# A change to a kernel

A Trainium2 kernel in Tile. Each change is traced through the code before it is run; then its result is given, and at the end why.

## The inputs

From the reference program:

~~~python
D_MODEL = 1024
BATCH = 1
SEQ = 256
DEPTH = 2
CHUNK = 64
GDN_HEADS = 8
GDN_DK = 128
GDN_DV = 128
GDN_CONV = 4
GDN_QK = GDN_HEADS * GDN_DK
GDN_V = GDN_HEADS * GDN_DV
GDN_IN = 2 * GDN_QK + 2 * GDN_V + 2 * GDN_HEADS
GDN_DT_MIN = 1e-3
GDN_DT_MAX = 1e-1
S5_GROUP = 16
S5_GROUPS = D_MODEL // S5_GROUP
S5_STATE = 64
S5_DT_MIN = 1e-3
S5_DT_MAX = 1e-1
D_FF = 11 * D_MODEL // 4
N_EXPERTS = 8
TOP_K = 2
D_FF_EXPERT = D_FF // 2
N_EVEN = (DEPTH + 1) // 2
N_ODD = DEPTH // 2
ALPHA = (2 * DEPTH) ** 0.25
BETA_INIT = (8 * DEPTH) ** -0.25
LN_EPS = 1e-5
NORM_EPS = 1e-6
DEPTH_2 = 1
PLE_DIM = 256
CONV_WIDTH = D_MODEL // 2
CONV_HEADS = 8
CONV_K = 3
SGU_WIDTH = D_MODEL // 2
SGU_HEADS = 8
SGU_HEAD_DIM = SGU_WIDTH // SGU_HEADS
CHUNK_2 = 128
MIX_WIDTH = CONV_WIDTH + SGU_WIDTH
IN_PROJ_WIDTH = 3 * CONV_WIDTH + 2 * SGU_WIDTH
N_GROUPS = 4
EXPERTS_PER_GROUP = 8
TOP_K_INNER = 2
D_EXPERT = D_MODEL // 2
EPS = 1e-6
_drawn_inputs = setup_inputs
def setup_inputs(seed=0):
    out = dict(first_inputs(seed))
    for name, value in second_inputs(seed + 1).items():
        if name != "x":
            out[name + "_2"] = value
    return out
def setup_inputs(seed=0):
    import zlib
    import numpy as np
    out = dict(_drawn_inputs(seed))
    spreads = {}
    factors = {'gdn_norm_g': 2.873,
     's5_lam_re': 8.0,
     's5_b_re': 3.083,
     's5_c_re': 3.142,
     'moe_b_router': 8.0,
     'g_sgu_2': 3.185,
     'b_group_2': 6.615,
     'b_router_2': 3.582,
     'g_ple_2': 7.891}
    for name, (base, spread) in spreads.items():
        noise = np.random.default_rng([zlib.crc32(name.encode()), seed]).standard_normal(out[name].shape)
        drawn = base * np.exp(spread * noise) if base else spread * noise
        out[name] = jnp.asarray(drawn.astype(out[name].dtype))
    for name, factor in factors.items():
        out[name] = (out[name] * factor).astype(out[name].dtype)
    return out
~~~

## The kernel

This version passes the check below. Parts that the changes do not touch are left out, as marked.

~~~python
import numpy as np
import concourse.bass as bass
import concourse.tile as tile
from concourse import mybir
from concourse.masks import make_identity
F32 = mybir.dt.float32
F32R = mybir.dt.float32r
U8 = mybir.dt.uint8
I32 = mybir.dt.int32
U32 = mybir.dt.uint32
AF = mybir.ActivationFunctionType
ALU = mybir.AluOpType
AX = mybir.AxisListType
PSUM = bass.MemoryType.PSUM
P = 128
D = 1024
NT = 2
KD = 8
# ... lines 19 to 22 left out
HB = 2
# ... lines 24 to 46 left out
class Pinned:
    def __init__(self, tc, engine):
        self.tc, self.engine = tc, engine
    def __getattr__(self, name):
        f = getattr(self.engine, name)
        return lambda *a, **k: self.tc.keep_in_program_order(f(*a, **k))
# ... lines 53 to 60 left out
class Net:
    def __init__(self, tc, es, ins):
# ... lines 63 to 65 left out
        self.rp = es.enter_context(tc.tile_pool(name="raw", bufs=NRAW))
        self.hp = es.enter_context(tc.tile_pool(name="split", bufs=HB))
        self.ps = es.enter_context(tc.tile_pool(name="psum", bufs=1, space=PSUM))
        self.sm = es.enter_context(tc.tile_pool(name="small", bufs=2))
# ... lines 70 to 75 left out
        self.ident = c.tile([P, P], F32, name="ident")
# ... lines 77 to 82 left out
        self.hp1 = es.enter_context(tc.tile_pool(name="split1", bufs=1))
# ... lines 84 to 107 left out
    def nm(self, s):
        self.uid += 1
        return f"{s}{self.uid}"
    def mm(self, bufs=4):
        return self.ps.tile([P, 512], F32, tag="mm", name=self.nm("mm"), bufs=bufs)
    def tr(self, bufs=2):
        return self.ps.tile([P, 512], F32, tag="tr", name=self.nm("tr"), bufs=bufs)
    def sp(self, bufs=2):
        return self.ps.tile([P, 512], F32, tag="sp", name=self.nm("sp"), bufs=bufs)
# ... lines 117 to 119 left out
        pool, bufs = self.raws[0]
# ... lines 121 to 124 left out
        return pool.tile([P, 2048], F32, tag="raw", name=self.nm("raw"), bufs=bufs)
    def load_any(self, ap, a, b):
        if self.raws[0][0] != "parts":
            return self.load(ap, a, b)
        self.raws = self.raws[1:] + self.raws[:1]
        h = a // 2
        v = [self.hp1.tile([P, 1024], F32, tag=n, name=self.nm("half")).rearrange("p (a b) -> p a b", a=h) for n in ("hi", "lo")]
        for x in range(2):
            self.nc.sync.dma_start(v[x], ap[:, x * h:(x + 1) * h])
        return Parts(*v, h)
    def load(self, ap, a, b):
        v = self.raw_tile()[:, : a * b].rearrange("p (a b) -> p a b", a=a)
        self.nc.sync.dma_start(v, ap)
        return v
    def split(self, v, a, b):
        n = a * b
        pool, bufs = self.splits[self.nsplit % len(self.splits)]
        self.nsplit += 1
        hi = pool.tile([P, 1024], F32R, tag="hi", name=self.nm("hi"), bufs=bufs)
        lo = pool.tile([P, 1024], F32R, tag="lo", name=self.nm("lo"), bufs=bufs)
# ... lines 145 to 167 left out
        t.matmul(ps, lh, wh, start=first, stop=False)
        t.matmul(ps, lh, wl, start=False, stop=False)
        self.product = t.matmul(ps, ll, wh, start=False, stop=last)
    def dense(self, xh, xl, w, k0, kn, n0, n, ps, first=True, last=True, then=None, lag=0):
        kc = 2048 // n
        k = 0
        late = []
        while k < kn:
            m = min(kc, kn - k)
            v = self.load(w[(k0 + k) * P:(k0 + k + m) * P, n0:n0 + n].rearrange("(k p) n -> p k n", p=P), m, n)
            g = max(1, 1024 // n)
            for j0 in range(0, m, g):
                js = range(j0, min(j0 + g, m))
                h, l = self.split(v[:, j0:j0 + len(js), :], len(js), n)
                self.tick()
                if then is not None and k + j0 > 0:
                    then()
                    then = None
                def go(b, js=js, k=k, j0=j0, h=h, l=l):
                    s = slice(b * P, (b + 1) * P)
                    for j in js:
                        self.mm3(ps[b][:, :n], xh[:, k0 + k + j, s], xl[:, k0 + k + j, s], h[:, j - j0, :], l[:, j - j0, :],
                                 first and k + j == 0, last and k + j == kn - 1)
                go(0)
                late.append(go)
                if len(late) > lag:
                    late.pop(0)(1)
            k += m
        for go in late:
            go(1)
    def to_T(self, xs, xh, xl, gain=None, kt=KD, view=None, pin=False):
        nc = self.nc
        T = Pinned(self.tc, nc.tensor) if pin else nc.tensor
        done = []
        for k in range(0, kt, 2):
            n = min(2, kt - k)
            ps = self.tr()
            for j in range(n):
                for b in range(NT):
                    T.transpose(ps[:, (j * 2 + b) * P:(j * 2 + b + 1) * P], xs[b][:, (k + j) * P:(k + j + 1) * P], self.ident)
            for j in range(n):
                sl = slice(k + j, k + j + 1)
                h, l = xh[:, sl, :], xl[:, sl, :]
                v = ps[:, j * 256:(j + 1) * 256]
                if view is not None:
                    h, l = view(h)[:, 0], view(l)[:, 0]
                    v = v.rearrange("p (b j s) -> p b j s", b=2, s=4)
                else:
                    h, l = h[:, 0], l[:, 0]
                if gain is None:
                    if view is None:
                        if j == 0:
                            m = slice(k, k + n)
                            a = ps[:, :n * 256].rearrange("p (a b) -> p a b", a=n)
                            c = nc.scalar.copy(xh[:, m, :], a)
                            d = nc.vector.tensor_tensor(out=xl[:, m, :], in0=a, in1=xh[:, m, :].bitcast(F32), op=ALU.subtract)
                            done.append((c, d))
                    else:
                        nc.scalar.copy(h, v)
                        nc.vector.tensor_tensor(out=l, in0=v, in1=h.bitcast(F32), op=ALU.subtract)
                else:
                    g = gain[:, sl]
                    nc.scalar.activation(h, v, AF.Copy, scale=g)
                    nc.vector.scalar_tensor_tensor(out=l, in0=v, scalar=g, in1=h.bitcast(F32), op0=ALU.mult, op1=ALU.subtract)
        return done
# ... lines 233 to 237 left out
    def sqrt_ahead(self):
        return Pinned(self.tc, self.nc.scalar).sqrt(self.sm.tile([P, 1], F32, tag="sqa", name=self.nm("sqa")), self.ones[:, 0:1])
    def bcast_row(self, pool, ap, n, tag, bufs=None):
# ... lines 241 to 245 left out
        V, A = nc.vector, nc.scalar
# ... lines 247 to 331 left out
    def gdn(self, pool, xs, outs):
        nc, i = self.nc, self.i
        V, A, T, G = nc.vector, nc.scalar, nc.tensor, nc.gpsimd
        H = 8
        w = i["gdn_w_in"]
        def t(shape, name, dt=F32, bufs=1):
            return pool.tile(shape, dt, tag=name, name=self.nm(name), bufs=bufs)
# ... lines 339 to 353 left out
        V.tensor_tensor(out=fi, in0=fi, in1=pi, op=ALU.bitwise_xor)
# ... lines 355 to 360 left out
        V.tensor_tensor(out=i2, in0=self.ident[:40, 0:8], in1=self.ident[:40, 32:40], op=ALU.add)
# ... lines 362 to 377 left out
        V.tensor_scalar(out=bt, in0=bt, scalar1=1.0, scalar2=None, op0=ALU.add)
# ... lines 379 to 381 left out
        V.tensor_scalar(out=y[s8], in0=pba[s8, :256], scalar1=dtb[s8], scalar2=None, op0=ALU.add)
        V.scalar_tensor_tensor(out=ay[s8], in0=y[s8], scalar=-1.0, in1=y[s8], op0=ALU.mult, op1=ALU.max)
        A.activation(ay[s8], ay[s8], AF.Exp, scale=-1.0)
        Pinned(self.tc, A).activation(ea[s8], alog[s8], AF.Exp)
        A.activation(ay[s8], ay[s8], AF.Ln, bias=1.0)
        V.scalar_tensor_tensor(out=gr[s8], in0=y[s8], scalar=0.0, in1=ay[s8], op0=ALU.max, op1=ALU.add)
        V.tensor_scalar(out=gr[s8], in0=gr[s8], scalar1=ea[s8], scalar2=-1.0, op0=ALU.mult, op1=ALU.mult)
# ... lines 389 to 404 left out
        V.tensor_tensor(out=rw[s8], in0=p0[0:8, :256], in1=rw[0:8].bitcast(F32), op=ALU.subtract)
# ... lines 406 to 446 left out
        E = t([P, H, 384], "E"); LT = t([P, H, 384], "LT")
        B = t([P, 16, 16], "B"); X = t([P, 2, 16, 16], "X"); tp = t([P, 16, 16], "tp")
        DD = t([P, 2, 16, P], "DD")
# ... lines 450 to 466 left out
        for n in range(2):
# ... lines 468 to 473 left out
            for h in range(4 * n, 4 * n + 4):
                pl = self.sp()
# ... lines 476 to 526 left out
        for n in range(2):
            conv4(512 * n, lambda j: qT[:, 4 * n + j, :])
            sumsq(qT, n, ssq)
            for h in range(4 * n, 4 * n + 4):
                pl = self.tr()
# ... lines 532 to 553 left out
        for n in range(2):
            po = [self.mm() for _ in range(NT)]
# ... lines 556 to 574 left out
        oT = t([P, 2, KD, 256], "DD", F32R)
        oh, ol = oT[:, 0], oT[:, 1]
        for n in range(2):
            po = pos[n]
# ... lines 579 to 609 left out
    def proj(self, h, l, kt, w, part, end):
# ... lines 611 to 618 left out
    def ffn(self, pool, xh, xl, xs, outs):
        nc, i = self.nc, self.i
        F = 2816
        def t(shape, name, dt=F32, bufs=1):
            return pool.tile(shape, dt, tag=name, name=self.nm(name), bufs=bufs)
        hh = t([P, F // P, 256], "hh", F32R); hl = t([P, F // P, 256], "hl", F32R)
        for n0 in range(0, F, 512):
            n = min(512, F - n0)
            pa = [self.mm() for _ in range(NT)]
# ... lines 628 to 648 left out
        V, A, G = Pinned(self.tc, nc.vector), Pinned(self.tc, nc.scalar), nc.gpsimd
# ... lines 650 to 660 left out
        V.tensor_scalar(out=k, in0=th, scalar1=0.15915494309189535, scalar2=M, op0=ALU.mult, op1=ALU.add)
        V.tensor_scalar(out=k, in0=k, scalar1=-M, scalar2=None, op0=ALU.add)
        for z in (6.28125, 1.9350051879882812e-03, 3.0199159819567e-07):
            V.scalar_tensor_tensor(out=th, in0=k, scalar=-z, in1=th, op0=ALU.mult, op1=ALU.add)
        V.tensor_scalar(out=th, in0=th, scalar1=3.1415925, scalar2=-3.1415925, op0=ALU.min, op1=ALU.max)
# ... lines 666 to 669 left out
        A.activation(cm, th, AF.Sin, scale=0.5)
        yield
        A.activation(th2, x, AF.Tanh, scale=0.5)
        yield
        V.scalar_tensor_tensor(out=cm, in0=cm, scalar=-2.0, in1=cm, op0=ALU.mult, op1=ALU.mult)
        V.tensor_scalar(out=em, in0=th2, scalar1=-1.0, scalar2=1.0, op0=ALU.mult, op1=ALU.add)
        V.reciprocal(em, em)
        V.scalar_tensor_tensor(out=em, in0=th2, scalar=2.0, in1=em, op0=ALU.mult, op1=ALU.mult)
        ar, ai, a1 = v("ar"), v("ai"), v("a1")
        V.scalar_tensor_tensor(out=ai, in0=em, scalar=1.0, in1=sn, op0=ALU.add, op1=ALU.mult)
        V.scalar_tensor_tensor(out=a1, in0=em, scalar=1.0, in1=cm, op0=ALU.add, op1=ALU.mult)
# ... lines 681 to 698 left out
    def s5_prep(self, pool, dram, keep, half, res):
        nc, i = self.nc, self.i
        V, A, T, G = (Pinned(self.tc, e) for e in (nc.vector, nc.scalar, nc.tensor, nc.gpsimd))
        dq, st = nc.sync.dma_start, nc.gpsimd.dma_start
        def t(shape, name, dt=F32, bufs=1):
            return pool.tile(shape, dt, tag=name, name=self.nm(name), bufs=bufs)
# ... lines 705 to 746 left out
        V.tensor_scalar(out=ri_, in0=ri_, scalar1=4, scalar2=1, op0=ALU.logical_shift_right, op1=ALU.bitwise_and)
        V.tensor_copy(rx[:, 1:2], ri_)
        V.tensor_scalar(out=rx[:, 0:1], in0=rx[:, 1:2], scalar1=-1.0, scalar2=1.0, op0=ALU.mult, op1=ALU.add)
        zt = self.zt().rearrange("p a b -> p (a b)")
        def inputs():
            bt = t([P, 4, 64], "bt")
            two = [zt[:, c:c + 512].rearrange("p (a r b) -> p a r b", a=4, r=2) for c in (0, 1024)]
            def load(q):
                Wq = t([P, 4, 2, 64], "Wq", bufs=2); bq = t([P, 2, 4, 64], "bq", bufs=2)
                for x in range(2):
                    h = slice(64 * x, 64 * x + 64)
                    dq(Wq[h].rearrange("p a r b -> p (a r b)"), src[4 * x:4 * x + 4, 512 * q:512 * q + 512].unsqueeze(1).to_broadcast([4, 16, 512]))
                    dq(bq[h].rearrange("p r a b -> p (r a b)"), i["s5_b1"][:, q].unsqueeze(0).to_broadcast([2, 32, 512]))
                return Wq, bq
# ... lines 761 to 797 left out
        def outputs():
            for q in range(4):
                o8 = slice(8 * q, 8 * q + 8)
                C = t([P, 2, 8, 4, 16], "C", bufs=2); ct = t([P, 8, 16], "ct"); o = t([P, 8, 16], "bo"); Wp = t([P, 2, 8, 2, 16], "Wp")
# ... lines 802 to 866 left out
    def s5(self, pool, tabs, xh, xl):
        nc, i = self.nc, self.i
        V, A, T, G = nc.vector, nc.scalar, nc.tensor, nc.gpsimd
        m4, rx, dB, dT, dC, dR = tabs
        def t(shape, name, dt=F32, bufs=1):
            return pool.tile(shape, dt, tag=name, name=self.nm(name), bufs=bufs)
# ... lines 873 to 925 left out
        def outputs(q, tb, S):
            B, Tc, Cb, R, cf = tb
            py = self.mm()
# ... lines 929 to 972 left out
    def s5_glu(self, pool, hh, hl, wr, br, xs, outs):
        nc, i = self.nc, self.i
        V, A, T, G = nc.vector, nc.scalar, nc.tensor, nc.gpsimd
        def t(shape, name, dt=F32, bufs=1):
            return pool.tile(shape, dt, tag=name, name=self.nm(name), bufs=bufs)
# ... lines 978 to 982 left out
        def turn():
            behind(self.tc, self.sqrt_ahead(), xT.pop())
            xT.append(self.raw_tile().rearrange("p (k c) -> p k c", k=KD))
            for k in (0, 2, 4):
                self.to_rows(rows, xT[0], k)
            xT.append(self.tr())
            self.logits(xT[0], wg, 8, xT[1], range(LK))
# ... lines 990 to 1005 left out
        nc, T, G = self.nc, self.nc.tensor, self.nc.gpsimd
# ... lines 1007 to 1023 left out
    def to_T32(self, xs, xT, gain, bias=None, ks=range(0, KD, 2), banks=()):
# ... lines 1025 to 1040 left out
    def logits(self, xT, w, m, pl=None, ks=range(KD)):
        pl = self.sp() if pl is None else pl
# ... lines 1043 to 1050 left out
        V = self.nc.vector
# ... lines 1052 to 1057 left out
        V.tensor_tensor(out=oh, in0=self.iota[:, :8].unsqueeze(1).to_broadcast([P, 4, 8]),
                        in1=fi.rearrange("p b k -> p (b k)").unsqueeze(2).to_broadcast([P, 4, 8]), op=ALU.is_equal)
        o = oh.rearrange("p (b k) e -> p b k e", b=NT)
        self.last = V.tensor_tensor(out=sel, in0=o[:, :, 0], in1=o[:, :, 1], op=ALU.add)
        def weigh(gates, scale=None, first=None):
# ... lines 1063 to 1074 left out
    def slots(self, t, sel, E, slot, cmax, last=None, between=lambda last: None):
        nc = self.nc
        V, T = nc.vector, nc.tensor
        ps = self.sp()
# ... lines 1079 to 1082 left out
        V.scalar_tensor_tensor(out=slot.rearrange("p b e -> p (b e)"), in0=ps[:, :2 * E], scalar=1.0,
                               in1=sel.rearrange("p b e -> p (b e)"), op0=ALU.add, op1=ALU.mult)
        V.tensor_scalar(out=slot, in0=slot, scalar1=-1.0, scalar2=None, op0=ALU.add)
# ... lines 1086 to 1089 left out
        V.tensor_reduce(out=mx, in_=pc[0:1, 0:E], axis=AX.X, op=ALU.max)
        V.tensor_copy(cmax, mx)
    def onehot(self, out, slot, iota, E, C, base=0):
# ... lines 1093 to 1109 left out
    def halves(self, src, hi, lo):
        self.nc.scalar.copy(hi, src)
        self.nc.vector.tensor_tensor(out=lo, in0=src, in1=hi.bitcast(F32), op=ALU.subtract)
    def overflow(self, cmax, cap, E, F, halves, slot, gates, w1, w3, w2, acc, bases, tile, gain, bias=None):
        tc, nc = self.tc, self.nc
        V, A, T = nc.vector, nc.scalar, nc.tensor
# ... lines 1116 to 1118 left out
        with tc.If(cnt > cap):
            for base in bases:
                with tc.For_i(0, E, 1) as e:
# ... lines 1122 to 1138 left out
                    po = self.sp()
                    oT = tile("oT", 256)
# ... lines 1141 to 1143 left out
                    hT = []
                    for n0 in range(0, F, NW):
                        n = min(NW, F - n0)
                        pa, pb = self.mm(), self.mm()
# ... lines 1148 to 1161 left out
                    for x in range(2):
                        y = tile(f"y{x}", NW)
                        c = slice(x * NW, (x + 1) * NW)
                        py = self.mm()
# ... lines 1166 to 1170 left out
                        for b in range(NT):
                            pz = self.mm()
# ... lines 1173 to 1175 left out
        def tile(name, n):
            tag, size, bufs = tags[name]
            return (self.hp if tag in ("hi", "lo") else self.hp1 if tag in ("hi1", "lo1") else pool).tile([P, size], F32, tag=tag.rstrip("1"), name=self.nm(tag), bufs=bufs)[:, :n]
        return tile
    def moe1(self, pool, zt, finish, routing, xs, outs):
        nc, i = self.nc, self.i
        V, A, T, G = nc.vector, nc.scalar, nc.tensor, nc.gpsimd
        E, F, C, GE = 8, 1408, 96, 4
        w1, w3, w2 = i["moe_w1"], i["moe_w3"], i["moe_w2"]
        def t(shape, name, dt=F32, bufs=1):
            return pool.tile(shape, dt, tag=name, name=self.nm(name), bufs=bufs)
        r = self.rtile
        gain, bias = self.lnc[:, 2], self.lnc[:, 6]
        slot = r([P, NT, E], "slot"); gates = r([P, NT, E], "gates"); cmax = r([1, 1], "cmax", I32)
        lg = r([P, NT, E], "lg"); sel = r([P, NT, E], "sel")
        wg, c, xT, pl = routing
# ... lines 1192 to 1199 left out
        def mid(mean, rstd, row):
            for b in range(NT):
                V.scalar_tensor_tensor(out=lg[:, b], in0=c[:, 0], scalar=mean[:, b], in1=pl[:, b * E:(b + 1) * E], op0=ALU.mult, op1=ALU.add)
# ... lines 1203 to 1208 left out
        A.copy(zh[:, 1], zt[:, 1])
        G.tensor_tensor(out=zl[:, 1], in0=zt[:, 1], in1=zh[:, 1].bitcast(F32), op=ALU.subtract)
        c0 = A.copy(zh[:, 0], zt[:, 0])
        state = {}
        def gather(e):
            OH = t([P, NT, GE, C], "OH", F32R, 2)
            v0, v = (self.onehot(OH[:, b], slot[:, b, e:e + GE], self.iota, GE, C) for b in range(NT))
            if e == 0:
                behind(self.tc, V.tensor_tensor(out=zl[:, 0], in0=zt[:, 0], in1=zh[:, 0].bitcast(F32), op=ALU.subtract), v)
            xg = t([P, KD * GE * C], "xg", F32, 2).rearrange("p (k n) -> p k n", k=KD)
            for k in range(KD):
                pg = self.sp()[:, :GE * C]
                n = 0
                for src in (zh, zl):
                    for b in range(NT):
                        T.matmul(pg, src[:, b, k * P:(k + 1) * P], OH[:, b].rearrange("p e c -> p (e c)"), start=n == 0, stop=n == 3)
                        n += 1
                if k % 2:
                    A.activation(xg[:, k], pg, AF.Identity, scale=gain[:, k:k + 1], bias=bias[:, k:k + 1])
                else:
                    V.tensor_scalar(out=xg[:, k], in0=pg, scalar1=gain[:, k:k + 1], scalar2=bias[:, k:k + 1], op0=ALU.mult, op1=ALU.add)
                yield OH, xg.rearrange("p k (e c) -> p k e c", e=GE)
        def up(e, r, then=lambda k: None):
            xg = state["g"][1][:, :, e % GE]
            n, kc, c0 = ((512, 2, 0), (192, 4, 1024))[r]
            pg, pu, pt = (self.mm() for _ in range(3))
            def cols(v, k, x):
                return v[:, k, n * x:n * x + n] if r == 0 else v[:, k].rearrange("p (j x c) -> p x j c", x=2, c=64)[:, x]
            def to(p, lo, m):
                return p[lo:lo + m, :n] if r == 0 else p[lo:lo + m, :n].rearrange("p (j c) -> p j c", c=64)
            for k0 in range(0, KD, kc):
                v = [self.load(w[e, k0 * P:(k0 + kc) * P, c0:c0 + 2 * n].rearrange("(k p) n -> p k n", p=P), kc, 2 * n) for w in (w1, w3)]
                for z, p in ((0, pg), (1, pu)):
                    for k in range(kc):
                        for x in range(2):
                            T.matmul(to(p, 64 * x, 64), xg[:, k0 + k, 0:64], cols(v[z], k, x), start=k0 + k == 0, stop=k0 + k == KD - 1)
                for k in range(kc):
                    for z in range(2):
                        for x in range(2):
                            T.matmul(to(pt, 64 * z + 32 * x, 32), xg[:, k0 + k, 64:96], cols(v[z], k, x), start=k0 + k == 0, stop=k0 + k == KD - 1)
                then(k0 // kc)
            s, s2 = ((self.ph, self.hp1)[r].tile([P, 1024], F32, tag=x, name=self.nm("s"))[:, :n] for x in ("hi", "lo"))
            A.activation(s, pg[:, :n], AF.Silu)
            V.tensor_tensor(out=s, in0=s, in1=pu[:, :n], op=ALU.mult)
            A.activation(s2[64:128], pt[0:64, :n], AF.Silu)
            V.tensor_tensor(out=s2[64:128], in0=s2[64:128], in1=pt[64:128, :n], op=ALU.mult)
            state["s", r] = s, s2
        def turn(e, r):
            s, s2 = state.pop(("s", r))
            if r == 0:
                state["hT"] = t([P, 11, C], "hT", F32, 2)
            hT = state["hT"]
            pt, p2 = self.tr(), self.tr()
            m, js = ((P, 4), (64, 3))[r]
            for j in range(js):
                T.transpose(pt[:m, j * P:(j + 1) * P], s[:, j * m:(j + 1) * m], self.ident)
            for j in range(js):
                T.transpose(p2[:m, j * 64:(j + 1) * 64], s2[64:128, j * m:(j + 1) * m], self.ident[64:128, 64:128])
            for x in range(2):
                h = hT[:, 4 * x:4 * x + 4] if r == 0 else hT[64 * x:64 * x + 64, 8:11]
                copy = V.tensor_copy if x else A.copy
                copy(h[:, :, 0:64], pt[:m, :js * P].rearrange("p (j x c) -> p x j c", x=2, c=64)[:, x])
                copy(h[:, :, 64:96], p2[:m, :js * 64].rearrange("p (j x c) -> p x j c", x=2, c=32)[:, x])
        def down(e, then=lambda q: None):
            hT = state["hT"]
            ps = [self.mm()[:, :256] for _ in range(3)]
            for q in range(0, 11, 2):
                m = min(2, 11 - q)
                v = self.load(w2[e, q * P:(q + m) * P, :].rearrange("(k p) n -> p k n", p=P), m, D)
                for n in range(3):
                    for f in range(m):
                        for u in range(4):
                            c, x = (u, n) if u < 3 else (n, 3)
                            T.matmul(ps[n][32 * u:32 * u + 32], hT[:, q + f, 32 * c:32 * c + 32], v[:, f, 256 * x:256 * x + 256],
                                     start=q + f == 0, stop=q + f == 10)
                then(q // 2)
            yh, yl = (self.hp.tile([P, 4, 256], F32R, tag=x, name=self.nm("y")) for x in ("hi", "lo"))
            for n in range(3):
                self.halves(ps[n], yh[:, n], yl[:, n])
                for y in (yh, yl):
                    G.tensor_copy(y[32 * n:32 * n + 32, 3], y[96:128, n])
            po = self.tr()
            oT = t([P, 256], "oT", F32R, 2)
            for b in range(NT):
                T.transpose(po[:C, b * P:(b + 1) * P], state["g"][0][:, b, e % GE, :].bitcast(F32), self.ident)
            A.copy(oT[:C], po[:C, :256])
            state["y"] = yh, yl, oT
        def spread(e):
            yh, yl, oT = state.pop("y")
            for x in range(2):
                for b in range(NT):
                    pz = self.sp()
                    for n, y in enumerate((yh, yl)):
                        T.matmul(pz, oT[:C, b * P:(b + 1) * P], y[:C, 2 * x:2 * x + 2].rearrange("p a c -> p (a c)"), start=n == 0, stop=n == 1)
                    a = acc[b][:, 512 * x:512 * x + 512]
                    V.scalar_tensor_tensor(out=a, in0=pz, scalar=gates[:, b, e:e + 1], in1=a, op0=ALU.mult, op1=ALU.add)
        for state["g"] in gather(0):
            pass
        weigh(gates, first=c0)
        tags = {"col": ("col", 4, 1), "oh": ("hi", 1024, HB), "xg": ("hi", 1024, HB), "y0": ("hi", 1024, HB), "y1": ("hi", 1024, HB),
                "oT": ("oT", 256, 2), "s": ("lo1", 1024, 1), "wt": ("hT", 11 * C, 2), "h0": ("lo", 1024, HB), "h1": ("lo", 1024, HB), "h2": ("hi1", 1024, 1)}
        self.overflow(cmax, C, E, F, (zh, zl), slot, gates, w1, w3, w2, [past[:, b] for b in range(NT)], [C, C + P], self.scratch(pool, tags), gain, bias)
        apply()
        for e in range(E):
            up(e, 0, lambda k, e=e: spread(e - 1) if k == 2 and e > 0 else None)
# ... lines 1314 to 1318 left out
            up(e, 1, lambda k, e=e: turn(e, 0) if k == 0 else None)
            ahead, got = iter(gather(e + 1) if e % GE == GE - 1 and e + 1 < E else ()), []
            def then(q, e=e):
                if q == 1:
                    turn(e, 1)
                for _ in range(2 if q else 0):
                    got.extend(x for x in [next(ahead, None)] if x is not None)
            down(e, then)
            if got:
                state["g"] = got[0]
# ... lines 1329 to 1333 left out
    def rms(self, sq, x, r, eps=1e-6, first=None):
# ... lines 1335 to 1337 left out
        self.rsqrt(r, r, 1.0 / D, eps)
    def mix(self, pool, zt, apply, xs):
        nc, i = self.nc, self.i
        V, A, T, G = nc.vector, nc.scalar, nc.tensor, nc.gpsimd
        def t(shape, name, dt=F32, bufs=1):
            return pool.tile(shape, dt, tag=name, name=self.nm(name), bufs=bufs)
# ... lines 1344 to 1349 left out
        gs = self.bcast_row(pool, i["g_sgu_2"], 512, "gs", 1)
# ... lines 1351 to 1356 left out
        Pinned(self.tc, G).affine_select(out=ws, in_=ws, pattern=[[0, 8], [1, P]], compare_op=ALU.is_ge, fill=0.0, base=0, channel_multiplier=-1)
        r = [t([P, 1], f"r{b}") for b in range(NT)]
        def panel(n, then=None):
            ps = [self.mm() for _ in range(NT)]
            self.dense(xh, xl, w, 0, KD, 512 * n, 512, ps, then=then)
# ... lines 1362 to 1364 left out
        gh, gl = (t([P, 4, 256], n, F32R) for n in ("yh", "yl"))
        pv = panel(4)
        def gate():
            for b in range(NT):
                self.rms(uv[:, b].rearrange("p n c -> p (n c)"), xs[b], r[b], first=self.copies[-1])
            for b in range(NT):
                v = vn[:, b, :]
                A.activation(v, pv[b], AF.Gelu_apprx_tanh, scale=r[b])
# ... lines 1373 to 1377 left out
                V.tensor_scalar(out=v, in0=v, scalar1=ag[:, 0:1], scalar2=rs, op0=ALU.subtract, op1=ALU.mult)
                V.tensor_tensor(out=v, in0=v, in1=gs, op=ALU.mult)
        ps = panel(3, gate)
        for b in range(NT):
            A.activation(u[:, b, :], ps[b], AF.Gelu_apprx_tanh, scale=r[b])
        for b in range(NT):
            pm = self.sp()
# ... lines 1385 to 1390 left out
        self.to_T([u[:, b, :] for b in range(NT)], gh, gl, kt=4)
        cg, bg = u, vn
        ps = panel(1)
        for b in range(NT):
            A.activation(cg[:, b, :], ps[b], AF.Copy, scale=r[b])
        ps = panel(2)
        for b in range(NT):
            V.scalar_tensor_tensor(out=cg[:, b, :], in0=ps[b], scalar=r[b], in1=cg[:, b, :], op0=ALU.mult, op1=ALU.mult)
        ps = panel(0)
        for b in range(NT):
            A.activation(bg[:, b, :], ps[b], AF.Copy, scale=r[b])
        yh, yl = Parts(xh, gh), Parts(xl, gl)
        po = [self.mm() for _ in range(NT)]
        def conv():
            self.sqrt_ahead()
            cb = []
            for j in range(0, 4, 2):
                cb.append([f() for f in (self.tr, self.sp)])
                for x, y in zip(cb[-1], (cg, bg)):
                    for n in range(4):
                        T.transpose(x[:, n * P:(n + 1) * P], y[:, n % 2, (j + n // 2) * P:(j + n // 2 + 1) * P], self.ident)
            for j in range(4):
                pt, pb = (x[:, j % 2 * 256:j % 2 * 256 + 256] for x in cb[j // 2])
                cv = t([P, 256], "cv", bufs=2)
                A.activation(cv, pt, AF.Copy, scale=cw[:, j, 2:3])
                for d in range(1, 3):
                    V.scalar_tensor_tensor(out=cv[:, d:], in0=pt[:, :256 - d], scalar=cw[:, j, 2 - d:3 - d], in1=cv[:, d:], op0=ALU.mult, op1=ALU.add)
                V.tensor_tensor(out=cv, in0=cv, in1=pb, op=ALU.mult)
                self.halves(cv, xh[:, j, :], xl[:, j, :])
        self.dense(yh, yl, i["w_out_2"], 4, 4, 0, 512, po, last=False, then=conv)
        sums = self.rtile([P, NT, 3], "sums")
        for n, (n0, c) in enumerate(self.PARTS):
            ps = [self.mm() for _ in range(NT)] if n else po
            if n == 2:
                xT = self.zt().rearrange("p b (k c) -> p (b k) c", c=256)
            self.dense(yh, yl, i["w_out_2"], 0, KD if n else 4, n0, c, ps, first=n > 0,
                       then=(lambda: self.to_T32(xs, xT, gf, ks=(0, 2, 4), banks=(self.tr, self.sp))) if n == 2 else None)
            for b in range(NT):
                x = xs[b][:, n0:n0 + c]
                V.tensor_tensor(out=x, in0=x, in1=ps[b][:, :c], op=ALU.add)
                A.activation(t([P, 512], "mx")[:, :c], x, AF.Square, accum_out=sums[:, b, n:n + 1])
        for k, bank in ((6, self.sp), (7, self.tr)):
            pt = bank()
            for b in range(NT):
                T.transpose(pt[:, b * P:(b + 1) * P], xs[b][:, k * P:(k + 1) * P], self.ident)
            if k == 6:
                A.activation(xT[:, k], pt[:, :256], AF.Copy, scale=gf[:, k:k + 1])
# ... lines 1438 to 1451 stand in the diff
        E, C, F = 32, 64, 512
        wg, wu, wd = i["w_gate_2"], i["w_up_2"], i["w_down_2"]
        def t(shape, name, dt=F32, bufs=1):
            return pool.tile(shape, dt, tag=name, name=self.nm(name), bufs=bufs)
        r_ = self.rtile
        gp = r_([P, KD], "gp"); nc.scalar.dma_start(gp, i["g_ple_2"])
        slot = r_([P, NT, E], "slot"); gates = r_([P, NT, E], "gates"); cmax = r_([1, 1], "cmax", I32)
        wr = r_([P, KD, 36], "wr"); br = r_([P, 36], "br")
        for c0, n, v in [(0, 4, i["w_group_2"])] + [(4 + 8 * g, 8, i["w_router_2"][g]) for g in range(4)]:
            behind(self.tc, nc.scalar.dma_start(wr[:, :, c0:c0 + n], v.rearrange("(k p) n -> p k n", p=P)), self.copies[WB])
        Pinned(self.tc, G).dma_start(br[:, 0:4], i["b_group_2"].partition_broadcast(P))
        Pinned(self.tc, G).dma_start(br[:, 4:36], i["b_router_2"].partition_broadcast(P))
        r = r_([P, NT, 1], "r")
        V.tensor_reduce(out=r[:, :, 0], in_=sums, axis=AX.X, op=ALU.add)
        self.rsqrt(r, r, 1.0 / D, 1e-6)
        p = self.sm.tile([P, NT, 256], F32, tag="lnf", name=self.nm("p"))
        nc.scalar.dma_start(p, i["p_2"].rearrange("(b p) n -> p b n", p=P))
        odd = lambda: t([P, 2048], "xg")
        self.raws += [("parts", 1), (None, odd), (None, lambda: self.zt().rearrange("p a b -> p (a b)"))]
        lg = r_([P, NT, 36], "lg")
        gl = r_([P, NT, 8], "gl"); m8 = r_([P, NT, 8], "gm8"); i8 = r_([P, NT, 8], "gi8", U32); f1 = r_([P, NT, 1], "f1"); nm = r_([P, NT], "nm")
        ex = r_([P, NT, 4], "ex"); gw = r_([P, NT], "gw"); og = r_([P, NT, 4], "og"); es = r_([P, NT, 8], "es"); s8 = r_([P, NT, 8], "s8")
        em = r_([P, NT * 4, 8], "em")
        Pinned(self.tc, V).memset(gl, -3e38)
        pl = self.logits(xT, wr, 36)
        for b in range(NT):
            V.scalar_tensor_tensor(out=gl[:, b, 0:4], in0=pl[:, b, 0:4], scalar=r[:, b], in1=br[:, 0:4], op0=ALU.mult, op1=ALU.add)
        for b in range(NT):
            V.scalar_tensor_tensor(out=lg[:, b, 4:36], in0=pl[:, b, 4:36], scalar=r[:, b], in1=br[:, 4:36], op0=ALU.mult, op1=ALU.add)
# ... lines 1481 to 1484 left out
        V.tensor_tensor(out=og, in0=self.iota[:, 0:4].unsqueeze(1).to_broadcast([P, NT, 4]), in1=f1.to_broadcast([P, NT, 4]), op=ALU.is_equal)
# ... lines 1486 to 1488 left out
        V.tensor_reduce(out=es, in_=em.rearrange("p (b g) e -> p b e g", b=NT), axis=AX.X, op=ALU.add)
        weigh = self.top2(r_, es, s8)
        sel = r_([P, NT, E], "sel")
# ... lines 1492 to 1497 left out
        self.slots(r_, sel, E, slot, cmax)
        xsh, xsl = (x.rearrange("p (b k) c -> p b (k c)", b=NT) for x in self.xT())
        A.activation(xsh[:, 0], xs[0], AF.Copy, scale=r[:, 0])
        x1 = self.hp.tile([P, D], F32, tag="hi", name=self.nm("x1"))
        A.activation(x1, xs[1], AF.Copy, scale=r[:, 1])
        A.copy(xsh[:, 1], x1)
        Pinned(self.tc, G).tensor_tensor(out=xsl[:, 1], in0=x1, in1=xsh[:, 1].bitcast(F32), op=ALU.subtract)
        c = V.scalar_tensor_tensor(out=xsl[:, 0], in0=xs[0], scalar=r[:, 0], in1=xsh[:, 0].bitcast(F32), op0=ALU.mult, op1=ALU.subtract)
        behind(self.tc, c, last)
        def weigh_groups():
# ... lines 1508 to 1513 left out
            spreadg(gates, es)
        GE = 4
        state = {}
        def gather(e):
            OH = t([P, NT, GE, C], "OH", F32R, 2)
            for b in range(NT):
                self.onehot(OH[:, b], slot[:, b, e:e + GE], self.iota, GE, C)
            if e // GE % 2:
                xg = odd().rearrange("p (k c) -> p k c", k=KD)
                xg = [xg[:, k] for k in range(KD)]
            else:
                xg = [x[:, k] for x in (self.ph.tile([P, 4, GE * C], F32, tag=n, name=self.nm("xg")) for n in ("hi", "lo")) for k in range(4)]
            for k in range(KD):
                pg = self.mm()[:, :GE * C]
                n = 0
                for src in (xsh, xsl):
                    for b in range(NT):
                        T.matmul(pg, src[:, b, k * P:(k + 1) * P], OH[:, b].rearrange("p e c -> p (e c)"), start=n == 0, stop=n == 3)
                        n += 1
                if k % 2:
                    V.tensor_scalar(out=xg[k], in0=pg, scalar1=gf[:, k:k + 1], scalar2=None, op0=ALU.mult)
# ... lines 1535 to 1617 stand in the diff
        V, A = nc.vector, nc.scalar
        def t(shape, name, dt=F32, bufs=1):
            return pool.tile(shape, dt, tag=name, name=self.nm(name), bufs=bufs)
        xh, xl = self.xT()
        self.to_T(xs, xh, xl, gain=gp)
        r = [t([P, 1], f"r{b}") for b in range(NT)]
        sm = [t([P, 3], f"sm{b}") for b in range(NT)]
        sq = t([P, D], "rmsq")
        for b in range(NT):
            self.rms(sq, xs[b], r[b])
        gf = t([P, D], "gf")
        L = self.PARTS[-1][0]
        for n, (n0, w) in enumerate(self.PARTS):
            s = slice(n0, n0 + w)
            ps = [self.mm() for _ in range(NT)]
            self.dense(xh, xl, i["w_ple_gate_2"], 0, KD, n0, w, ps)
            if n == 0:
                nc.sync.dma_start(gf, i["g_final_2"].partition_broadcast(P))
            for b in range(NT):
                g = t([P, 512], "g", F32, 4)[:, :w]
                A.activation(g, ps[b][:, :w], AF.Sigmoid, scale=r[b])
                x = xs[b][:, s]
                V.tensor_tensor(out=g, in0=g, in1=proj[:, b, s], op=ALU.mult)
# ... lines 1641 to 1644 left out
                else:
                    V.scalar_tensor_tensor(out=g, in0=x, scalar=1.0, in1=x, op0=ALU.mult, op1=ALU.mult, accum_out=sm[b][:, n:n + 1])
                    V.tensor_reduce(out=r[b], in_=sm[b], axis=AX.X, op=ALU.add)
                    V.tensor_scalar(out=r[b], in0=r[b], scalar1=1.0 / D, scalar2=1e-6, op0=ALU.mult, op1=ALU.add)
        for b in range(NT):
            A.sqrt(r[b], r[b])
            V.reciprocal(r[b], r[b])
            o = t([P, D], "o", F32, 2)
            h = 512
            A.activation(o[:, :h], xs[b][:, :h], AF.Copy, scale=r[b])
# ... lines 1655 to 1657 left out
def model(tc, es, a, out):
    nc = tc.nc
    K = Net(tc, es, a)
    xs = [K.act.tile([P, D], F32, name=f"x{b}") for b in range(NT)]
    for b in range(NT):
        nc.sync.dma_start(xs[b], a["x"][b * P:(b + 1) * P])
    with tc.tile_pool(name="gdn", bufs=1) as pool:
        xh, xl = K.gdn(pool, xs, xs)
    with tc.tile_pool(name="prep", bufs=1) as pp:
# ... lines 1667 to 1669 left out
        with tc.tile_pool(name="ffn", bufs=1) as pool:
            xh, xl = K.ffn(pool, xh, xl, xs, xs)
    K.route_consts(es.enter_context(tc.tile_pool(name="route", bufs=1)))
    with tc.tile_pool(name="s5", bufs=1) as pool:
        scan = K.s5(pool, tabs, xh, xl)
    K.more_raw(es.enter_context(tc.tile_pool(name="raw2", bufs=1)), N2)
    K.ph = es.enter_context(tc.tile_pool(name="split2", bufs=1))
    with tc.tile_pool(name="glu", bufs=1) as pool:
        zt, finish, routing = K.s5_glu(pool, *scan, xs, xs)
    K.splits = K.splits + [(K.ph, 1)]
    with tc.tile_pool(name="moe1", bufs=1) as pool:
        zt, apply = K.moe1(pool, zt, finish, routing, xs, xs)
        K.share = 0
    K.more_raw(es.enter_context(tc.tile_pool(name="raw3", bufs=1)), N3)
    with tc.tile_pool(name="mix", bufs=1) as pool:
        xT, gf, sums = K.mix(pool, zt, apply, xs)
    splits, K.splits = K.splits, [(K.hp, HB)] * HB
    with tc.tile_pool(name="moe2", bufs=1) as pool, tc.tile_pool(name="raw4", bufs=1) as pr:
        K.more_raw(pr, N4)
        proj, gp = K.moe2(pool, xs, xT, gf, sums)
        K.raws = [r for r in K.raws if r[0] not in (pr, "parts")]
    K.splits = splits
    with tc.tile_pool(name="plew", bufs=1) as pool:
        K.ple(pool, xs, proj, gp, out)
def _lay(i):
# ... lines 1695 to 1733 left out
    o['w_ple_gate_2']=i['w_ple_gate_2'][0]; o['w_ple_proj_2']=i['w_ple_proj_2'][0]
    o['g_final_2']=i['g_final_2']
    return o
def kernel(**inputs):
# ... lines 1738 to 1746 left out
    out = nc.dram_tensor("out_0_dram", (NT * P, D), F32, kind="ExternalOutput").ap()
# ... lines 1748 to 1751 left out
    return np.asarray(r.results[0]["out_0_dram"]).reshape(1, NT * P, D)
~~~

## The check

Each version is built for the chip and then run in the instruction-level simulator with its race detector on. The run must end, and the outputs must be finite and agree with the reference within bounds. A version can fail by a data race, a semaphore race, a deadlock, NaN or inf, wrong values, a read of memory that it has not written, or a refusal by the build. The simulator fills memory that was never written with NaN and refuses most reads of bytes that still belong to an earlier tile. Tile gives a tile its slot at its first write; tiles of one tag take their slots in the order in which the code first writes them, while other ready work may be reordered; a deadlock over slots is found when the kernel is built.

## Change 1, to the kernel above

~~~diff
--- before.py
+++ after.py
@@ -1438,14 +1438,21 @@
             else:
                 V.tensor_scalar(out=xT[:, k], in0=pt[:, :256], scalar1=gf[:, k:k + 1], scalar2=None, op0=ALU.mult)
         return xT, gf, sums
-    def ple_proj(self, p, ph, pl, out):
+    def ple_proj(self, p, pT, out):
         nc, i = self.nc, self.i
-        self.to_T(p, ph, pl, kt=2, pin=True)
+        T = Pinned(self.tc, nc.tensor)
+        ps = self.tr()
+        for k in range(2):
+            for b in range(NT):
+                T.transpose(ps[:, (k * 2 + b) * P:(k * 2 + b + 1) * P], p[b][:, k * P:(k + 1) * P], self.ident)
+        nc.scalar.copy(pT, ps.rearrange("p (k c) -> p k c", k=2))
+        w = self.load(i["w_ple_proj_2"].rearrange("(k p) n -> p k n", p=P), 2, D)
         for n in range(2):
-            ps = [self.mm() for _ in range(NT)]
-            self.dense(ph, pl, i["w_ple_proj_2"], 0, 2, 512 * n, 512, ps)
-            for b in range(NT):
-                nc.scalar.copy(out[:, b, 512 * n:512 * n + 512], ps[b])
+            for b in range(NT):
+                po = self.mm()
+                for k in range(2):
+                    nc.tensor.matmul(po, pT[:, k, b * P:(b + 1) * P], w[:, k, 512 * n:512 * n + 512], start=k == 0, stop=k == 1)
+                nc.scalar.copy(out[:, b, 512 * n:512 * n + 512], po)
     def moe2(self, pool, xs, xT, gf, sums):
         nc, i = self.nc, self.i
         V, A, T, G = nc.vector, nc.scalar, nc.tensor, nc.gpsimd
@@ -1535,83 +1542,102 @@
                 else:
                     A.activation(xg[k], pg, AF.Copy, scale=gf[:, k:k + 1])
             return OH, [x.rearrange("p (e c) -> p e c", e=GE) for x in xg]
+        gs = r_([P, E // 2], "gs")
+        def weights(e):
+            OH = state["g"][0]
+            ps = self.tr()
+            for p in range(0, GE, 2):
+                for b in range(NT):
+                    T.matmul(ps[:, p:p + 2], OH[:, b, p:p + 2, :].rearrange("p e c -> p (e c)").bitcast(F32), gates[:, b, e + p:e + p + 2],
+                             start=p + b == 0, stop=p == GE - 2 and b == 1)
+            v = ps[:, :GE].rearrange("p (a x) -> p a x", x=2)
+            for x in range(2):
+                V.tensor_copy(gs[64 * x:64 * x + 64, e // 2:e // 2 + GE // 2], v[64 * x:64 * x + 64, :, x])
         def up(e, q):
             OH, xg = state["g"]
             if q == 0:
-                state["pa", e] = self.mm()
-            pa = state["pa", e]
+                state["pa"] = self.mm()
+            pa = state["pa"]
             v = [self.load_any(w[e, q * 512:(q + 1) * 512, :].rearrange("(k p) n -> p k n", p=P), 4, 512) for w in (wg, wu)]
             for k in range(4):
                 for x in range(2):
                     T.matmul(pa[64 * x:64 * x + 64, :], xg[4 * q + k][:, e % GE, :], v[x][:, k, :], start=q + k == 0, stop=q == 1 and k == 3)
             if q == 1:
-                lo = self.hp.tile([P, 1024], F32, tag="lo", name=self.nm("ab"))
-                ab = lo[:, :F]
-                state["ab", e] = ab, lo[:, F:F + 4 * C].rearrange("p (f c) -> p f c", f=4)
-                A.activation(ab[0:64], pa[0:64], AF.Silu)
-                V.tensor_copy(ab[64:128], pa[64:128])
-                state["OH", e] = OH
+                if e % 2 == 0:
+                    state["ab"] = self.hp.tile([P, 1024], F32, tag="lo", name=self.nm("ab"))
+                    state["OH", e] = OH
+                ab = state["ab"]
+                A.activation(ab[0:64, :F], pa[0:64], AF.Silu)
+                V.tensor_copy(ab[64:128, :F], pa[64:128])
+                state["hT", e] = ab[:, F + e % 2 * 4 * C:F + (e % 2 + 1) * 4 * C].rearrange("p (f c) -> p f c", f=4)
+                state["ab", e] = ab
         def turn(e):
-            ab, hT = state.pop(("ab", e))
+            ab, hT = state.pop(("ab", e)), state["hT", e]
             pf = self.tr()
             for f in range(4):
                 T.transpose(pf[:, f * P:(f + 1) * P], ab[:, f * P:(f + 1) * P], self.ident)
             pv = pf.rearrange("p (f x c) -> p f x c", f=4, x=2)
-            state["hT", e] = hT
             A.copy(hT, pv[:, :, 0, :])
             V.tensor_tensor(out=hT, in0=hT, in1=pv[:, :, 1, :], op=ALU.mult)
         def down(e):
-            hT = state.pop(("hT", e))
-            py = self.mm()
+            hT = [state.pop(("hT", e + x)) for x in range(2)]
+            py = [self.mm() for _ in range(2)]
             for q in range(2):
-                v = self.load_any(wd[e, q * 256:(q + 1) * 256, :].rearrange("(k p) n -> p k n", p=P), 2, 1024)
-                for k in range(2):
-                    for x in range(2):
-                        T.matmul(py[64 * x:64 * x + 64, :], hT[:, 2 * q + k, :], v[:, k, 512 * x:512 * x + 512], start=q + k == 0, stop=q + k == 2)
+                v = [self.load_any(wd[e + x, q * 256:(q + 1) * 256, :].rearrange("(k p) n -> p k n", p=P), 2, 1024) for x in range(2)]
+                for n in range(2):
+                    for k in range(2):
+                        for x in range(2):
+                            T.matmul(py[n][64 * x:64 * x + 64, :], hT[x][:, 2 * q + k, :], v[x][:, k, 512 * n:512 * n + 512],
+                                     start=q + k == 0, stop=q + k == 2)
             OH = state.pop(("OH", e))
             po = self.tr()
-            if e % 2 == 0:
+            if e % 4 == 0:
                 state["oT"] = self.sm.tile([P, 2, 256], F32R, tag="lnf", name=self.nm("oT"))
-            oT = state["oT"][:, e % 2]
-            for b in range(NT):
-                for x in range(2):
-                    T.matmul(po[64 * x:64 * x + 64, b * P:(b + 1) * P], OH[:, b, e % GE, :].bitcast(F32), self.ident, start=True, stop=True)
+            oT = state["oT"][:, e // 2 % 2]
+            for b in range(NT):
+                T.transpose(po[:, b * P:(b + 1) * P], OH[:, b, e % GE:e % GE + 2, :].rearrange("p e c -> p (e c)").bitcast(F32), self.ident)
             A.copy(oT, po[:, :256])
-            y = self.hp.tile([P, 2, 512], F32R, tag="hi", name=self.nm("y"))
-            yh, yl = y[:, 0], y[:, 1]
-            self.halves(py, yh, yl)
+            yh, yl = (self.hp.tile([P, 2, 512], F32R, tag="hi", name=self.nm("y")) for _ in range(2))
+            g = gs[:, e // 2:e // 2 + 1]
+            for n in range(2):
+                A.activation(yh[:, n], py[n], AF.Copy, scale=g)
+                V.scalar_tensor_tensor(out=yl[:, n], in0=py[n], scalar=g, in1=yh[:, n].bitcast(F32), op0=ALU.mult, op1=ALU.subtract)
             state["y", e] = yh, yl, oT
         def spread(e):
             yh, yl, oT = state.pop(("y", e))
-            for b in range(NT):
-                pz = [self.mm() if e == E - 1 else self.sp() for _ in range(2)]
-                for m, y in enumerate((yh, yl)):
-                    for x in range(2):
-                        rr = slice(64 * x, 64 * x + 64)
-                        T.matmul(pz[x], oT[rr, b * P:(b + 1) * P], y[rr], start=m == 0, stop=m == 1)
-                for x in range(2):
-                    a = xs[b][:, 512 * x:512 * x + 512]
-                    V.scalar_tensor_tensor(out=a, in0=pz[x], scalar=gates[:, b, e:e + 1], in1=a, op0=ALU.mult, op1=ALU.add)
+            for n in range(2):
+                for b in range(NT):
+                    pz = self.mm() if e == E - 2 else self.sp()
+                    for m, y in enumerate((yh, yl)):
+                        T.matmul(pz, oT[:, b * P:(b + 1) * P], y[:, n], start=m == 0, stop=m == 1)
+                    a = xs[b][:, 512 * n:512 * n + 512]
+                    V.tensor_tensor(out=a, in0=a, in1=pz, op=ALU.add)
         weigh_groups()
         tags = {"col": ("col", 4, 1), "oh": ("hi", 1024, HB), "oT": ("xg", 2048, 1), "s": ("OH", 512, 2), "wt": ("OH", 512, 2),
                 "xg": ("hi", 1024, HB), "y0": ("hi", 1024, HB), "y1": ("lo", 1024, HB), "h0": ("lo", 1024, HB)}
         self.overflow(cmax, C, E, F, (xsh, xsl), slot, gates, wg, wu, wd, xs, [64, 192], self.scratch(pool, tags), gf)
-        for e in range(E + 2):
+        for e in range(0, E + 2, 2):
             if e < E:
                 if e == PE_:
                     proj = self.zt()
-                    self.ple_proj([p[:, b] for b in range(NT)], *(t([P, 2, 256], "OH", F32R, 2) for _ in range(2)), proj)
+                    self.ple_proj([p[:, b] for b in range(NT)], t([P, 2, 256], "OH", F32, 2), proj)
                 if e % GE == 0:
                     state["g"] = gather(e)
+                    weights(e)
                 up(e, 0)
-            if 0 <= e - 1 < E:
+            if e > 0:
                 turn(e - 1)
-            if 0 <= e - 2:
+            if e < E:
+                up(e, 1)
+            if e > 0:
+                down(e - 2)
+            if e < E:
+                up(e + 1, 0)
+                turn(e)
+            if e > 0:
                 spread(e - 2)
             if e < E:
-                up(e, 1)
-            if 0 <= e - 1 < E:
-                down(e - 1)
+                up(e + 1, 1)
         return proj, gp
     def ple(self, pool, xs, proj, gp, out):
         nc, i = self.nc, self.i
~~~

### Trace

1. The diff, hunk by hunk.
- `ple_proj` takes one `pT` tile instead of a split pair. It puts four transposes in one `tr` bank, makes one copy and one `load` of [P,2,1024], then two matmuls into each of four `mm` tiles.
- `weights(e)` is new: a `gs` tile [P,16], four matmuls into `ps[:, 0:4]` of a `tr` bank, and two copies into `gs`.
- `up` makes one `lo` tile "ab" per pair, with two `hT` regions in its tail, and a single `state["pa"]`.
- `turn` takes `hT` from `state["hT", e]`.
- `down` serves two experts: two `py` banks, four loads, one 128-wide transpose per b, two `hi` tiles, and gates applied by `g`.
- `spread` contracts over 128 rows and adds.
- The loop steps by 2, with the order rearranged.

2. `ple_proj` layout. Transposes land at `(k*2+b)*P`: 0, 128, 256, 384, which fills 512 columns. `ps.rearrange("p (k c) -> p k c", k=2)` gives c = b*128+token, so `pT[:, k, b*P:(b+1)*P]` holds feature chunk k and token block b. The weights are loaded as "(k p) n", so row k*128+p pairs with it. The load is 2*1024 = 2048 elements, the width of a raw tile. Both operands are F32, and each group runs k=0 start, k=1 stop, in its own bank. `out` is covered for both n and both b. The values are those of the split form, in full fp32.

3. Tag "OH" has two slots of 512 floats; `pT` is 2*256 = 512. Can `pT` and the group tiles block each other? At a group boundary the previous OH lives until `down(e - 2)` in the same iteration; the other slot is free for `pT`. `gather(e)` then waits for either `pT`'s matmuls or that `down`, and neither depends on the new gather. No cycle forms. The old form wanted both slots for its pair, so demand fell.

4. Is `PE_` reached by the even loop? `if e == PE_` needs an even `PE_`, or `proj` would never be bound. The value stands in lines left out, and the diff does not alter it. This remains a residual risk that printed lines cannot decide.

5. `weights(0)`. The stationary operand is `OH[:, b, p:p+2, :]` with 2*64 = 128 columns; the moving one is `gates[:, b, e+p:e+p+2]`, two columns. The issue list is (p0,b0) start, (p0,b1), (p2,b0), (p2,b1) stop. Does (p2,b0) without start add to stale data? The Trainium skill's PSUM page says a starting matmul clears the written bits of the whole 2 KiB bank in the quadrants it writes. M is 128, so all four quadrants are cleared. Columns 2:4 then have clear bits, so (p2,b0) overwrites and (p2,b1) adds. Could (p2,b0) move ahead of the start? Both read `OH[:, 0]` and gates, become ready together, and (p0,b0) is the earlier write that opens the tile. TensorE matmuls complete in issue order by the skill. This closes.

6. Content of `gs`. Column p+j at row (x,c) is the sum over tokens of OH for expert p+x times the gate of expert p+j. Only j = x is wanted. `v[64x:64x+64, :, x]` takes columns x and 2+x in rows of half x, into `gs[..., e//2 : e//2+2]`. For e = 0, columns 0,1; e = 12, columns 6,7; e = 28, columns 14,15. All 16 columns and all 128 rows are written, each before its `down`. `weigh_groups()` writes gates before the loop. The copies stay in their partitions and read PSUM on VectorE, which is legal. `gs` adds 64 bytes of data per partition in its pool; growth is small.

7. `up` and `turn`, first trips. Iteration 0: `up(0,0)`, `up(0,1)` make ab(0) and write columns 0:512; `up(1,0)`; `turn(0)` reads 0:512 and writes hT(0) at 512:768; `up(1,1)` overwrites 0:512. Is that overwrite early? `turn(0)`'s transposes precede it in program order on the same tile, so Tile orders the write after the read. Iteration 2: `turn(1)` reads expert 1's activations and writes 768:1024. `down(0)` then pops hT 0 and 1. The indices close at F+8*C = 512+512 = 1024.

8. Slots of `lo` (two). Iteration 2 makes ab(2) in `up(2,1)` while ab(0) waits for `down(0)`: two live. Iteration 4's ab(4) needs ab(0), whose last reader `down(0)` was in iteration 2. There is no cycle. `state["pa"]` is replaced only at q == 0, after the previous q == 1 has read it.

9. `down(e)`. Flags: q+k is 0, 1, 1, 2, so start occurs once and stop once per half of each `py[n]`. The two halves sit in different quadrants, whose bits are cleared apart. `hT[x][:, 2*q+k, :]` pairs with rows q*256+k*128+p of `wd[e+x]`. A `Parts` load in the ring is still indexed as before, by k and a column slice. `mm` demand: pa(e), two py, then pa(e+1): four banks, and pa(e) is freed by copies already issued. PSUM totals 4+2+2 = 8 banks.

10. `oT` and gating. The transpose input is 128 by 128, with columns (x,c) matching the rows of py and gs. Index `e // 2 % 2` gives 0 at e = 0 and 1 at e = 2; the new tile comes at e = 4. The lnf pair holds `p` and one oT tile; by down(4) in iteration 6, `spread(2)` of iteration 4 has freed the old one, so a slot opens even if `p` is still held. `yh` is py*g rounded to F32R; `yl` is py*g minus `yh`, with one PSUM input and an SBUF scalar: legal. The two `hi` tiles are released by `spread(e - 2)` in the same iteration, before the next `down`.

11. `spread`. It multiplies `oT[:, b*P:(b+1)*P]` (K=128 slots) by `y[:, n]`; two accumulating matmuls give both experts' gated rows summed per token. A token that chose both gets both terms. The removed `gates` factor is now in y, so it is applied once. The add reads one PSUM operand. Overflow slots are outside the one-hot and still use `gates` in `overflow`.

12. Last trip, e = 32: `turn(31)`, `down(30)`, `spread(30)`; gs column 15, hT 30 and 31, OH saved at `up(30,1)`. The last spread uses `mm` because `e == E - 2`. Every expert is consumed once. Raw loads keep order of use; the ring loses one load, and the lines that rotate it are left out.

13. Weighing. No step ended in a fault. The riskiest new access is the unstarted matmul into columns 2:4 of `weights`, closed by `start=p + b == 0` clearing the whole bank first. What remains are the unseen `PE_`, the raw ring and the space total. The forecast is that the version passes.

Verdict before the run: it passes the check (chance of passing: 83 in 100).

### Result

The version passed the check. It also gave the right result on a Trainium2 chip.

## Why change 1 passed

A near version deadlocked:

~~~text
DeadlockException: Deadlock detected!
Tile OH2124_12148 (needed by I-12155, InstTensorTensor from kernel.py::223) is waiting for a slot of tag 'OH' of pool 'moe2' (bufs=2); all of that tag's slots are held by OH2055_11839, OH2123_12147.
Tile lo2135_12183 (needed by I-12185, InstTensorTensor from kernel.py::161) is waiting for a slot of tag 'lo' of pool 'split' (bufs=2); all of that tag's slots are held by ab2100_12054, lo2130_12161.
Tile raw2179_12404 (needed by I-12405, InstDMACopy from kernel.py::137) is waiting for a slot of tag 'raw' of pool 'raw2' (bufs=5); all of that tag's slots are held by raw2133_12180, raw2164_12331, raw2175_12383, raw2176_12385, raw2178_12402.
[cut]
~~~

From that version to this one:

~~~diff
--- before.py
+++ after.py
@@ -1439,12 +1439,19 @@
                 V.tensor_scalar(out=xT[:, k], in0=pt[:, :256], scalar1=gf[:, k:k + 1], scalar2=None, op0=ALU.mult)
         return xT, gf, sums
-    def ple_proj(self, p, ph, pl, out):
+    def ple_proj(self, p, pT, out):
         nc, i = self.nc, self.i
-        self.to_T(p, ph, pl, kt=2, pin=True)
+        T = Pinned(self.tc, nc.tensor)
+        ps = self.tr()
+        for k in range(2):
+            for b in range(NT):
+                T.transpose(ps[:, (k * 2 + b) * P:(k * 2 + b + 1) * P], p[b][:, k * P:(k + 1) * P], self.ident)
+        nc.scalar.copy(pT, ps.rearrange("p (k c) -> p k c", k=2))
+        w = self.load(i["w_ple_proj_2"].rearrange("(k p) n -> p k n", p=P), 2, D)
         for n in range(2):
-            ps = [self.mm() for _ in range(NT)]
-            self.dense(ph, pl, i["w_ple_proj_2"], 0, 2, 512 * n, 512, ps)
-            for b in range(NT):
-                nc.scalar.copy(out[:, b, 512 * n:512 * n + 512], ps[b])
+            for b in range(NT):
+                po = self.mm()
+                for k in range(2):
+                    nc.tensor.matmul(po, pT[:, k, b * P:(b + 1) * P], w[:, k, 512 * n:512 * n + 512], start=k == 0, stop=k == 1)
+                nc.scalar.copy(out[:, b, 512 * n:512 * n + 512], po)
     def moe2(self, pool, xs, xT, gf, sums):
         nc, i = self.nc, self.i
@@ -1614,5 +1621,5 @@
                 if e == PE_:
                     proj = self.zt()
-                    self.ple_proj([p[:, b] for b in range(NT)], *(t([P, 2, 256], "OH", F32R, 2) for _ in range(2)), proj)
+                    self.ple_proj([p[:, b] for b in range(NT)], t([P, 2, 256], "OH", F32, 2), proj)
                 if e % GE == 0:
                     state["g"] = gather(e)
~~~

The easiest place to break was tag "OH", which has two slots, when `ple_proj` runs while an earlier gather's one-hot is still held. That one-hot is last read in `down(e - 2)`, later in the loop body.

The near version took two "OH" tiles there. In the message OH2124 waits for a slot (InstTensorTensor, likely the `xl` subtraction in `to_T`), with both slots held by OH2055, likely the gather's one-hot, and OH2123, the pair's first half. Without its second half, `dense` cannot finish. Its split tile lo2130 stays, beside ab2100, so lo2135 waits; raw2133, likely the second projection load, stays too. raw2179 then waits for one of five raw slots. By the numbers in the names (two loads, one tile of `turn`, two loads) it and the other holders are likely loads of `up`, which are released by matmuls that need the blocked gather's `xg`. OH2055 is freed only through `down`. The printed part of the message does not name what holds `down` back; under the check's order rule its `po` bank, tag "tr", comes after the `ps` of `weights`, which needs that gather's one-hot.

The passing version asks for one tile, `t([P, 2, 256], "OH", F32, 2)`, so it fits the free slot. Its matmuls read `pT` and the raw `w` directly: no "hi" or "lo" tile is taken, and both `w` and `pT` are released without `down`. A following `gather` can take `pT`'s slot. Two slots and first-write order come from the code and the check's rules; the held tiles come from the message.

The trace in hindsight. The forecast was right. Step 3 decided it: one `pT` tile takes the free slot and leaves by its own matmuls. Its words "neither depends on the new gather" do not hold for `down` under the check's order rule: `po`, whose transposes read the old one-hot last, shares tag "tr" with `ps` of `weights`, which the code writes first and which needs the new one-hot. `pT`'s matmuls alone close it. The trace did not follow the removed `dense` through "lo" and raw.

Step 4 (`PE_`), step 6's pool for `gs`, step 11's overflow one-hot and step 12's ring rested on left-out lines; step 5's issue order rested partly on a guess. The pass settles `PE_`, space and the slots for this build, and the chip run gave the right values. Whether overflow ran is not shown.

To carry over. When a loop is regrouped so that a tile's last reader comes later or needs more tiles, check each helper called in between for how many slots it takes of the same tag, and whether its own "lo" and raw tiles can be released without that reader.
